# A change to a kernel

A Trainium2 kernel in raw Bass. Each change is traced through the code before it is run; then its result is given, and at the end why.

## The inputs

From the reference program:

~~~python
D_MODEL = 1024
BATCH = 1
SEQ = 1024
DEPTH = 1
GRID_W = 64
CTX_LEN = 256
HY_WIDTH = 512
HY_ORDER = 2
HY_COLS = (HY_ORDER + 1) * HY_WIDTH
S5_WIDTH = 512
S5_GROUP = 16
S5_GROUPS = S5_WIDTH // S5_GROUP
S5_STATE = 64
MIX_WIDTH = HY_WIDTH + S5_WIDTH
IN_COLS = HY_COLS + S5_WIDTH
SHORT_CONV = 3
POS_EMB_DIM = 33
FILTER_WIDTH = 64
FILTER_OUT = HY_ORDER * 2 * HY_WIDTH
DECAY_FAST = 0.3
DECAY_SLOW = 1.5
DECAY_TARGET = 1e-2
N_EXPERTS = 16
EXPERT_FF = 2816
CAPACITY_FACTOR = 2
N_MOD = 6
NORM_EPS = 1e-6
kernel_name = "hybrid_hyena_s5_ec_dit_block"
~~~

The reference program's inputs, by name, type and shape:

~~~text
x: float32 [1, 1024, 1024]
c: float32 [1, 1024]
ctx: float32 [1, 256, 1024]
c_ctx: float32 [1024]
mod_w: float32 [1, 1024, 6144]
mod_b: float32 [1, 6144]
norm1_g: float32 [1, 1024]
norm2_g: float32 [1, 1024]
w_in: float32 [1, 1024, 2048]
w_out: float32 [1, 1024, 1024]
conv_w: float32 [1, 3, 1536]
conv_b: float32 [1, 1536]
hy_w1: float32 [1, 33, 64]
hy_b1: float32 [1, 64]
hy_freq: float32 [1, 2, 64]
hy_w2: float32 [1, 64, 64]
hy_b2: float32 [1, 64]
hy_w3: float32 [1, 64, 2048]
hy_b3: float32 [1, 2048]
hy_bias: float32 [1, 2, 512]
s5_lam_re: float32 [1, 2, 32, 64]
s5_lam_im: float32 [1, 2, 32, 64]
s5_log_step: float32 [1, 2, 32]
s5_b_re: float32 [1, 2, 32, 64, 16]
s5_b_im: float32 [1, 2, 32, 64, 16]
s5_c_re: float32 [1, 2, 32, 16, 64]
s5_c_im: float32 [1, 2, 32, 16, 64]
s5_d: float32 [1, 512]
s5_glu_w: float32 [1, 512, 512]
s5_glu_b: float32 [1, 512]
router_w: float32 [1, 1024, 16]
ex_w_gate: float32 [1, 16, 1024, 2816]
ex_w_up: float32 [1, 16, 1024, 2816]
ex_w_down: float32 [1, 16, 2816, 1024]
final_g: float32 [1024]
~~~

## The kernel

This version passes the check below. Parts that the changes do not touch are left out, as marked.

~~~python
import math
from contextlib import ExitStack
import concourse.bass as bass
import numpy as np
from concourse import mybir
F32 = mybir.dt.float32
F32R = mybir.dt.float32r
I32 = mybir.dt.int32
U32 = mybir.dt.uint32
ALU = mybir.AluOpType
ACT = mybir.ActivationFunctionType
AX = mybir.AxisListType
P = 128
D = 1024
SEQ = 1024
CTX = 256
TOK = CTX + SEQ
KD = D // P
GRID = 64
HY = 512
HQ = HY // P
S5W = 512
NG, NP, NH = 32, 64, 16
PAIRS = NG // 2
T = 8
CH = TOK // T
CCH = CTX // T
XCH = SEQ // T
EPS = 1e-6
NE, FF, CAP = 16, 2816, 128
HALF = SEQ // 2
FEATS, FW = 33, 64
ROUND = 12582912.0
TURN = 6.2831845
INV_TURN = 1.0 / (2.0 * math.pi)
NEXP = 2 * (T + 1)
LAGS = (2 * T - 1) * NH
ROWS = {"c": (0, 8), "c_ctx": (8, 8), "norm1": (16, 8), "conv": (24, 36), "conv_b": (60, 12),
        "d": (72, 4), "glu_b": (76, 4), "mod_b": (80, 16)}
NROWS = 96
def shape_constants():
    low = np.arange(HALF // 2, dtype=np.float64)
    f = np.concatenate([low, HALF - 1 - low])
    tp = np.concatenate([np.arange(0, HALF, 2), np.arange(1, HALF, 2)]).astype(np.float64)
    out = {}
    def tiles(m):
        return m.reshape(4, P, -1).transpose(1, 0, 2)
    def blocks(mats):
        a = np.stack([tiles(m) for m in mats], 1)
        return np.ascontiguousarray(a.reshape(P, 4, 4, 4, P).transpose(3, 0, 1, 2, 4)).astype(np.float32)
    def ang(shift):
        return [2 * np.pi * np.outer(2 * tp + par + shift, f + 0.5) / (2 * SEQ) for par in range(2)]
    quarter = [2 * np.pi * np.outer(4 * low + r, low + 0.5) / (2 * SEQ) for r in range(4)]
    cos, sin = ([fn(a) for a in quarter] for fn in (np.cos, np.sin))
    mats = np.stack([sin[0], sin[2], sin[1], sin[3], cos[1], -cos[3], cos[0], cos[2], cos[1], cos[3], sin[1], -sin[3]])
    mats = mats.reshape(2, 6, 2, P, 2, P).transpose(4, 0, 3, 1, 2, 5)
    out["dft_filter"] = np.ascontiguousarray(mats.reshape(4, P, 6, 2, P)).astype(np.float32)
# ... lines 58 to 64 stand in the diff
    omega = 2.0 * np.pi * t / SEQ
    fr = np.linspace(1e-4, bands - 1, bands)
    out["feats_t"] = np.concatenate([tt[None], np.cos(np.outer(fr, omega)), -np.sin(np.outer(fr, omega))]).astype(np.float32)
    deltas = np.abs(np.linspace(math.log(1e-2) / 0.3, math.log(1e-2) / 1.5, HY))
    out["decay"] = np.ascontiguousarray(np.exp(-np.outer(tt, deltas)).reshape(8, P, HY).transpose(1, 0, 2)).astype(np.float32)
    steps = np.concatenate([np.arange(T + 1), np.arange(T, -1, -1), np.arange(CH)])
    out["steps"] = np.tile(steps.astype(np.float32), (P, 1))
    out["identity"] = np.eye(P, dtype=np.float32)
    return out
class Links:
    def __init__(self, eng, sem):
        self.eng, self.sem, self.n = eng, sem, 0
    def __call__(self, ins):
        self.n += 1
        ins.then_inc(self.sem, 1)
        self.eng.wait_ge(self.sem, self.n)
def bcast(ap, shape):
    return ap.unsqueeze(len(shape) - 1).to_broadcast(shape)
class Core:
    def __init__(self, nc, ctx, ins, consts, out):
        self.nc, self.ctx, self.i, self.c, self.out = nc, ctx, ins, consts, out
        self.base = -(-nc.sbuf_base // 32) * 32
        self.arena = ctx.enter_context(nc.sbuf_tensor("arena", [P, 206 * 256], F32))
        self.ps = ctx.enter_context(nc.psum_tensor("psum", [P, 8, 512], F32))
        a = self.arena
        kb = 256
        def at(first, n, start=0):
            return a[:, int((start + first) * kb):int((start + first) * kb) + int(n * kb)]
        self.at = at
        self.greg = at(0, 32)
        self.x2t = at(32, 16).rearrange("p (q t) -> p q t", q=HQ)
        self.v = at(176, 16).rearrange("p (j c) -> p j c", j=8)
        self.x1 = at(0, 16).rearrange("p (j c) -> p j c", j=8)
        self.spec = at(88, 32).rearrange("p (a f c) -> p a f c", a=4, f=4)
        self.ring = at(120, 32).rearrange("p (s n) -> p s n", s=4)
        self.tmp = at(152, 24)
        self.bc = at(176, 20).rearrange("p (b n) -> p b n", b=5)
        small = at(196, 8)
        self.cols = small[:, 0:NROWS]
        self.mod_cols = small[:, 96:128].rearrange("p (j w) -> p j w", w=2)
        self.ident = small[:, 128:256]
        self.ones = small[:, 256:384]
        self.rstd = small[:, 384:400]
        self.inv_col = small[:, 400:404]
        self.scale1 = small[:, 404:420].rearrange("p (w k) -> p w k", w=2)
        self.gate_t = small[:, 420:436]
        self.idx_t = small[:, 436:452].bitcast(I32)
        self.idx_now = small[:, 452:453].bitcast(U32)
        self.inv_row = small[:, 512:1024]
        self.small = small
        self.extra = small[:, 1024:2048]
        s5p = at(204, 2)
        self.steps = s5p[:, 0:NEXP + CH]
        self.tau8, self.r8 = s5p[:, 192:224], s5p[:, 224:256]
        dram = lambda name, *shape: nc.dram_tensor(name, shape, F32).ap()
        self.s5_in, self.s5_out = dram("scratch_s5_in", 4, P, 2048), dram("scratch_s5_out", 4, P, 2048)
        self.s5_local = dram("scratch_s5_local", PAIRS, 32, LAGS)
        self.G1, self.A2, self.SH2, self.G2, self.FG = range(5)
        self.spec_d = dram("scratch_spec", 2, 4, P, 2048)
        self.mod_d = dram("scratch_mod", 4, D)
        self.x1_d, self.x2_d = dram("scratch_x1", P, 8, HY), dram("scratch_x2", P, HQ, SEQ)
        self.z_u = nc.dram_tensor("scratch_u", (S5W, T, CH), F32).ap()
        self.z_y = nc.dram_tensor("scratch_y", (S5W, T, XCH), F32).ap()
        self.h2 = nc.dram_tensor("scratch_h2", (SEQ, D), F32).ap()
        self.moe = nc.dram_tensor("scratch_moe", (SEQ, D), F32).ap()
        self.stage_sems = []
    def over(self, name, first, n, dtype=F32R):
        return self.nc.alloc_sbuf_tensor_at(name, [P, n * 256], dtype, offset=self.base + first * 1024)[:, :]
    def sem(self, name):
        self.stage_sems.append(self.nc.alloc_semaphore(name=name))
        return self.stage_sems[-1]
    def end_stage(self):
        if self.stage_sems:
            self.nc.clear_and_free_semaphores(self.stage_sems)
            self.nc.all_engine_barrier()
        self.stage_sems = []
def prepare(k):
    nc, ps = k.nc, k.ps
    NC = 2 * PAIRS
    QA = 4
    NU, NSLOT = 24, 3
    tt, ts, stt = nc.vector.tensor_tensor, nc.vector.tensor_scalar, nc.vector.scalar_tensor_tensor
    sd = k.greg.rearrange("p (w j c) -> p w j c", w=2, j=8)
    ring = k.at(32, 16).rearrange("p (s n) -> p s n", s=2)
# ... lines 149 to 153 left out
    half = k.at(64, 4).rearrange("p (w c) -> p w c", w=2)
# ... lines 155 to 181 left out
    par = k.extra
    lt = par[:, 0:96]
    dt, xr, tau = par[:, 96:128], par[:, 128:160], par[:, 160:192]
    m2, q0, q1, w0, w1s = (par[:, 192 + 32 * i:224 + 32 * i] for i in range(5))
    cneg = par[:, 512:1024].rearrange("p (c h) -> p c h", c=NC)
    wmod = k.i["mod_w"].rearrange("l (k p) n -> p (l k) n", p=P)
    loaded, ready, turned, silu, colsd, hload, hmm, hready, sine, sload, rload, spread, sturned, bturned, brawd, ctd, bbd = (
        k.sem("a_" + n) for n in ("rows", "const", "turned", "silu", "cols", "hload", "hmm", "hready", "sine", "sload", "rload", "spread",
                                  "sturned", "bturned", "braw", "ct", "bbar"))
    used, ev, tr, rowput, kload, kmm, kf, absd, summed, asum, accd, amm, afree, sdr, own, pown, hybin = (
        k.sem("a_" + n) for n in ("used", "ev", "tr", "rowput", "kload", "kmm", "kf", "abs", "summed", "asum", "acc", "amm", "afree", "sd", "own", "pown", "hyb"))
    aready, adone, cn, otd, epd, bdd, str_, lmm, sev, put_in, put_out, put_lw = (
        k.sem("s_" + n) for n in ("aready", "adone", "cneg", "ot", "ep", "bd", "tr", "lmm", "ev", "put_in", "put_out", "put_lw"))
    dmm, cp, done = (k.sem("d_" + n) for n in ("mm", "cp", "done"))
    wgot = [k.sem(f"a_w{s}") for s in range(NSLOT)]
    biasin = [k.sem(f"a_bias{s}") for s in range(2)]
    dgot = [k.sem(f"d_got{s}") for s in range(2)]
    sput = [k.sem(f"d_put{s}") for s in range(2)]
    row_banks = (6, 0)
    def table(eng, link, out, q, d, cre, cim, first, sign, s0, s1):
        cols = slice(d * PAIRS + QA * q, d * PAIRS + QA * q + QA)
        e = slice(first[d], first[d] + T)
# ... lines 204 to 216 left out
    with nc.Block() as block:
        @block.sync
        def _(sp):
# ... lines 220 to 222 left out
            def unit(u):
                c4, kk = divmod(u, 8)
# ... lines 225 to 235 left out
            def row_out(c4):
                sp.wait_ge(ev, c4 + 1)
                for g in range(4):
                    r, h = divmod(4 * (c4 - 1) + g, 2)
                    sp.dma_start(k.mod_d[r:r + 1, h * 512:h * 512 + 512], mod_rows[32 * g:32 * g + 1, c4 % 2, :]).then_inc(rowput, 16)
            def dft(h):
                if h >= 2:
                    sp.wait_ge(dmm, 3 * (h - 2) + 3)
                sp.dma_start(ring[:, h % 2, 0:1536], k.c["dft_filter"][h % 4].rearrange("p m k n -> p (m k n)")).then_inc(dgot[h % 2], 16)
            def spec_out(i):
                order, g = divmod(i, 2)
                sp.wait_ge(done, 6 * i + 6)
# ... lines 248 to 341 left out
        def _(pe):
            def unit(u):
                c4, kk = divmod(u, 8)
# ... lines 345 to 374 left out
            def step(i):
                h, s = i // 3, i % 6
                pe.wait_ge(dgot[h % 2], 16 * (h // 2 + 1))
                if i >= 3:
                    pe.wait_ge(done, i - 2)
                m = ring[:, h % 2, 0:1536].rearrange("p (m k n) -> p m k n", m=6, k=2)
# ... lines 381 to 388 left out
            def quarter(q):
                pe.wait_ge(afree, q // 2 + 1)
                pe.wait_ge(epd, q + 1)
                for i in range(4):
                    r, d = divmod(i, 2)
# ... lines 394 to 470 left out
            pe.wait_ge(done, 12)
# ... lines 472 to 492 left out
        def _(act):
# ... lines 494 to 513 left out
            def half_of(i):
                act.wait_ge(dmm, i + 1)
                if i >= 6:
                    act.wait_ge(done, i - 5)
                nc.scalar.activation(half[:, (i // 3) % 2, :], ps[:, 1, :], ACT.Copy).then_inc(cp, 1)
            def quarter(q):
                for i in range(4):
                    r, d = divmod(i, 2)
# ... lines 522 to 570 left out
        def _(dve):
            link = Links(dve, own)
# ... lines 573 to 607 left out
            def even(i):
                h = i // 3
                dve.wait_ge(cp, h + 1)
                if h % 2:
                    dve.wait_ge(summed, 8 * (i // 12) + 7)
                tt(even_p[h % 2], ps[:, 0, :], half[:, h % 2, :], ALU.add)
                tt(even_m[h % 2], ps[:, 0, :], half[:, h % 2, :], ALU.subtract).then_inc(done, 1)
                dve.wait_ge(done, i + 1)
            def odd(i):
# ... lines 617 to 621 left out
                if s == 1:
                    tt(o[:, 1, :], b, even_p[0], ALU.add)
                    tt(o[:, 3, :], b, even_p[0], ALU.subtract).then_inc(done, 1)
                elif s == 2:
                    tt(o[:, 1, :], b, even_m[0], ALU.subtract)
                    tt(o[:, 3, :], b, even_m[0], ALU.add).then_inc(done, 1)
                elif s == 4:
                    tt(o[:, 0, :], even_p[1], b, ALU.add)
                    tt(o[:, 2, :], even_p[1], b, ALU.subtract).then_inc(done, 1)
                else:
                    tt(o[:, 0, :], even_m[1], b, ALU.add)
                    tt(o[:, 2, :], even_m[1], b, ALU.subtract).then_inc(done, 1)
                dve.wait_ge(done, i + 1)
# ... lines 635 to 640 left out
            def diagonals(q):
# ... lines 642 to 645 left out
                for w in range(2):
                    p = slice(NP * w, NP * w + NP)
# ... lines 648 to 780 left out
def mix(k):
    nc, ps = k.nc, k.ps
# ... lines 783 to 811 left out
    array = lambda first: k.at(first, 2.5).rearrange("p (c j) -> p c j", j=CH)
    cs = [(array(first), array(first + 2.5)) for first in (0, 5, 10, 170)]
    t3, t4 = array(15), array(17.5)
    t12 = [(array(first), array(first + 2.5)) for first in (20, 122)]
    bu = [(array(first), array(first + 2.5)) for first in (160, 25)]
    turn_t, dec = array(30), array(32.5)
    uc = [k.at(first, 2.5).rearrange("p (g j) -> p g j", j=CH) for first in (156, 192, 165)]
# ... lines 819 to 822 left out
    got = [k.sem(f"p_x{s}") for s in range(NX)]
    wgot = [k.sem(f"p_w{s}") for s in range(NW)]
    uout = [k.sem(f"p_uout{s}") for s in range(3)]
    x1o, x2o = ([k.sem(f"p_{n}out{q}") for q in range(HQ)] for n in ("x1", "x2"))
    ss, mean, root, inv, norm, tr, ev, hhi, hlo = (k.sem("p_" + n) for n in ("ss", "mean", "root", "inv", "norm", "tr", "ev", "hhi", "hlo"))
    mm, mid, conv, own, whi, wlo, vtr, vev, pre = (k.sem("p_" + n) for n in ("mm", "mid", "conv", "own", "whi", "wlo", "vtr", "vev", "pre"))
    tgot, ogot = k.sem("q_in"), k.sem("q_out")
    ugot = [k.sem(f"q_u{b}") for b in range(3)]
    yput = [k.sem(f"q_put{b}") for b in range(2)]
    smm, sev, angs, angc, sins, omm, oev, scand, std = (k.sem("q_" + n) for n in ("smm", "sev", "angs", "angc", "sins", "omm", "oev", "scan", "std"))
    w_in = k.i["w_in"].rearrange("l (k p) n -> p (l k) n", p=P)
    spans = [slice(0, 512), slice(512, 1024), slice(0, CTX)]
    def columns_of(n):
        return slice(n * P - CTX, n * P - CTX + P) if n >= 2 else slice(n * P, n * P + P)
# ... lines 837 to 840 left out
    with nc.Block() as block:
        @block.sync
        def _(sp):
# ... lines 844 to 848 left out
            def weights(n):
                if n >= NW:
                    sp.wait_ge(mm, last_unit[n - NW] + 1)
# ... lines 852 to 867 left out
            def out_tables(q):
                if q:
                    sp.wait_ge(omm, q)
                else:
                    sp.wait_ge(mm, last_unit[2] + 2)
# ... lines 873 to 929 left out
            sp.dma_start(k.ring[:, 0, :], k.c["dft_signal"][0].rearrange("p m k n -> p (m k n)")).then_inc(pre, 16)
# ... lines 931 to 937 left out
        def _(pe):
# ... lines 939 to 945 left out
            def product(i):
# ... lines 947 to 958 left out
                last.then_inc(mm, 1)
# ... lines 960 to 968 left out
            def states(q):
# ... lines 970 to 975 left out
                for c in range(C):
                    d, a = divmod(c, A)
# ... lines 978 to 991 left out
            def outputs(q):
# ... lines 993 to 996 left out
                for w in range(2):
                    for a in range(A):
                        p = slice(NP * w, NP * w + NP)
# ... lines 1000 to 1026 left out
        def _(act):
# ... lines 1028 to 1036 left out
            def scaled(n):
                act.wait_ge(inv, n // 2 + 1)
# ... lines 1039 to 1045 left out
            def high_part(n):
                act.wait_ge(wgot[n % NW], 16 * (n // NW + 1))
                if n >= NW:
                    act.wait_ge(mm, last_unit[n - NW] + 1)
                nc.scalar.activation(whigh[n % NW], wraw[n % NW], ACT.Copy).then_inc(whi, 1)
            def middle(i):
                n, s = units[i]
                c = chunks[n]
                act.wait_ge(mm, i + 1)
# ... lines 1055 to 1059 left out
                elif 11 <= n < 15:
                    act.wait_ge(x2o[n - 11], 16)
                elif n == 15:
# ... lines 1063 to 1072 left out
            def sines(q):
                cos, sin = cs[q % 4]
# ... lines 1075 to 1153 left out
        def _(dve):
            link = Links(dve, own)
# ... lines 1156 to 1159 left out
            def inverses(ch):
                dve.wait_ge(root, ch + 1)
                nc.vector.reciprocal(rstd(ch), rstd(ch)).then_inc(inv, 1)
# ... lines 1163 to 1184 left out
            def inputs(i):
                n, s = units[i]
                dve.wait_ge(mm, i + 1)
# ... lines 1188 to 1193 left out
            def keep(m):
                q, r = divmod(m, 2)
# ... lines 1196 to 1210 left out
            def angles(q):
                cos, sin = cs[q % 4]
                if q == 3:
                    dve.wait_ge(uout[2], 16)
                for d in range(2):
                    cols = slice(d * PAIRS + A * q, d * PAIRS + A * q + A)
# ... lines 1217 to 1224 left out
            def factors(q):
                for d in range(2):
                    cols = slice(d * PAIRS + A * q, d * PAIRS + A * q + A)
                    link(nc.vector.tensor_copy(dec[:, A * d:A * d + A, :], bcast(k.r8[:, cols], [P, A, CH])))
                link(nc.vector.memset(dec[:, :, 0:1], 0.0))
            def turn_in(q):
                cos, sin = cs[q % 4]
                (bre, bim), (t1, t2) = bu[q % 2], t12[q % 2]
                dve.wait_ge(sins, 2 * q + 2)
                dve.wait_ge(sev, C * (q + 1))
                if q >= 2:
                    dve.wait_ge(omm, q - 1)
                if q == 1:
                    dve.wait_ge(mm, last_unit[2] + 2)
                tt(t1, bre, cos, ALU.mult)
                tt(t3, bim, sin, ALU.mult)
                tt(t2, bim, cos, ALU.mult)
                link(tt(t4, bre, sin, ALU.mult))
                tt(t1, t1, t3, ALU.add)
                link(tt(t2, t2, t4, ALU.subtract))
            def scans(q):
                (bre, bim), (t1, t2) = bu[q % 2], t12[q % 2]
                nc.vector.tensor_tensor_scan(flat(bre), flat(dec), flat(t1), 0.0, ALU.mult, ALU.add)
                nc.vector.tensor_tensor_scan(flat(bim), flat(dec), flat(t2), 0.0, ALU.mult, ALU.add).then_inc(scand, 1)
                dve.wait_ge(scand, q + 1)
            def turn_back(q):
                cos, sin = cs[q % 4]
                (bre, bim), (t1, t2) = bu[q % 2], t12[q % 2]
                tt(t1, bre, cos, ALU.mult)
                tt(t3, bim, sin, ALU.mult)
                tt(t2, bre, sin, ALU.mult)
                link(tt(t4, bim, cos, ALU.mult))
                tt(t1, t1, t3, ALU.subtract)
                tt(t2, t2, t4, ALU.add).then_inc(std, 1)
            means(0)
            inverses(0)
            evacuate(0)
            means(1)
            inverses(1)
            evacuate(1)
            evacuate(2)
            low_part(0)
            evacuate(3)
            means(2)
            inverses(2)
            evacuate(4)
            low_part(1)
            unit(0)
            evacuate(5)
            means(3)
            inverses(3)
            low_part(2)
            unit(1)
            evacuate(6)
            evacuate(7)
            means(4)
            inverses(4)
            unit(2)
            evacuate(8)
            evacuate(9)
            angles(0)
            for i in range(3, 8):
                unit(i)
            angles(1)
            unit(8)
            factors(0)
            angles(2)
            unit(9)
            for q in range(NQ):
                i = 8 + 3 * q
                if q == 0:
                    unit(i + 2)
                    turn_in(q)
                    scans(q)
                    turn_back(q)
                else:
                    turn_in(q)
                    unit(i + 1)
                    scans(q)
                    turn_back(q)
                    unit(i + 2)
                if q + 3 < NQ:
                    angles(q + 3)
                if q + 1 < NQ:
                    factors(q + 1)
                unit(i + 3)
            for i in range(33, len(units)):
# ... lines 1312 to 1318 stand in the diff
    u = k.at(160, 16).rearrange("p (w c) -> p w c", w=8)
    ul = k.at(16, 16).rearrange("p (q n) -> p q n", q=4)
# ... lines 1321 to 1327 stand in the diff
    with nc.Block() as block:
        @block.sync
        def _(sp):
# ... lines 1331 to 1337 stand in the diff
            for f in range(1, 4):
                signal(f)
                spectra(0, f)
            sp.dma_start(k.x1, k.x1_d).then_inc(xgot, 16)
            sp.dma_start(k.x2t, k.x2_d).then_inc(xgot, 16)
            for i in range(4):
                sp.wait_ge(mm, i + 1)
                inverse(i)
                if i:
                    sp.wait_ge(done, i)
                    spectra(1, i - 1)
            sp.wait_ge(done, 4)
            spectra(1, 3)
            for par in range(2):
                sp.wait_ge(inv, 4 * par + 4)
                signal(2 * par)
                signal(2 * par + 1)
            sp.wait_ge(fin, 8)
            sp.dma_start(k.yl, k.z_y.rearrange("(q p) t j -> p q (t j)", p=P)).then_inc(ygot, 16)
            for q in range(4):
                sp.dma_start(ul[:, q, :].rearrange("p (t j) -> p t j", t=T), k.z_u[q * P:(q + 1) * P, :, CCH:CH]).then_inc(ygot, 16)
            for i in range(4):
                sp.wait_ge(mm, i + 5)
                inverse(i)
            for n, row in enumerate((k.G1, k.SH2, k.A2, k.G2)):
                sp.dma_start(k.bc[:, row, :], k.mod_d[n:n + 1, :].to_broadcast([P, D])).then_inc(rgot, 16)
            sp.dma_start(k.bc[:, k.FG, :], k.i["final_g"].rearrange("(a n) -> a n", a=1).to_broadcast([P, D])).then_inc(rgot, 16)
            sp.wait_ge(done, 8)
            sp.dma_start(k.wo, k.i["w_out"].rearrange("l (q p) n -> p (l q) n", p=P)).then_inc(wgot, 16)
            sp.dma_start(k.gw, k.i["s5_glu_w"].rearrange("l (q p) n -> p (l q) n", p=P)).then_inc(ggot, 16)
            sp.dma_start(norm2, k.i["norm2_g"].to_broadcast([P, D])).then_inc(rgot, 16)
            sp.wait_ge(ggot, 16)
        @block.tensor
        def _(pe):
            def forward(order, f, mats):
                m = k.ring[:, f, :].rearrange("p (m k n) -> p m k n", m=4, k=4)
                for mat in mats:
# ... lines 1375 to 1396 stand in the diff
                for f in range(4):
# ... lines 1398 to 1404 stand in the diff
                        pe.wait_ge(fin, 8)
# ... lines 1406 to 1428 stand in the diff
                for f in range(4):
                    i = 4 * order + f
                    act.wait_ge(mm, i + 1)
                    if i >= 2:
                        act.wait_ge(done, i - 1)
                    b = bank(order, f)
                    nc.scalar.activation(half[:, f % 2, 0, :], ps[:, b + 1, :], ACT.Copy)
                    nc.scalar.activation(half[:, f % 2, 1, :], ps[:, b + 3, :], ACT.Copy).then_inc(cp, 1)
            for q in range(4):
                act.wait_ge(pre, q + 1)
                nc.scalar.activation(k.yl[:, q, :], k.yl[:, q, :], ACT.Gelu_apprx_tanh).then_inc(gel, 1)
            act.wait_ge(wgot, 16)
            act.wait_ge(inv, 12)
            for kk in (3, 0, 1):
                nc.scalar.activation(k.w_high[kk], k.wo[:, kk, :], ACT.Copy).then_inc(whi, 1)
            for q in range(4):
                act.wait_ge(fin, 13 + q)
                nc.scalar.activation(k.x_high[q], k.x2t[:, q, :], ACT.Copy).then_inc(xhi, 1)
        @block.vector
        def _(dve):
            link = Links(dve, own)
            tt = nc.vector.tensor_tensor
            def combine(order, f):
                i = 4 * order + f
                dve.wait_ge(cp, i + 1)
                dve.wait_ge(sgot[f], 16 * order + 16)
                b = bank(order, f)
                co, so = half[:, f % 2, 0, :], half[:, f % 2, 1, :]
                re, um, reb, umb = (u[:, i, :] for i in range(4))
# ... lines 1458 to 1464 stand in the diff
                    tt(t0, a, kre, ALU.mult)
                    tt(t1, m, kim, ALU.mult)
                    tt(t2, m, kre, ALU.mult)
                    link(tt(t3, a, kim, ALU.mult))
                    tt(a, t0, t1, ALU.add)
# ... lines 1470 to 1481 stand in the diff
                tt(t0, re, um, ALU.add)
                tt(t1, umb, reb, ALU.add)
                tt(t2, re, um, ALU.subtract)
                link(tt(t3, umb, reb, ALU.subtract))
                tt(re, t0, t1, ALU.add)
                tt(um, t2, t3, ALU.add)
                tt(reb, t3, t2, ALU.subtract)
                link(tt(umb, t0, t1, ALU.subtract))
                for a, m in enumerate((re, um, reb, umb)):
                    last = nc.vector.scalar_tensor_tensor(gp[:, a, :], m, root, gm[:, a, :], ALU.mult, ALU.add)
                link(last)
                for a, m in enumerate((re, um, reb, umb)):
                    last = nc.vector.scalar_tensor_tensor(gm[:, a, :], m, -root, gm[:, a, :], ALU.mult, ALU.add)
                last.then_inc(done, 1)
                dve.wait_ge(done, i + 1)
            def gated(n):
                par, tile = divmod(n, 4)
                dve.wait_ge(inv, 9 + n)
                o = k.x2t[:, tile, :].rearrange("p (q e r) -> p r e q", e=2, r=2)[:, par]
                nc.vector.scalar_tensor_tensor(o, ps[:, bank(1, 0) + n % 4, :].rearrange("p (e q) -> p e q", e=2), k.inv_col[:, tile:tile + 1], o, ALU.mult, ALU.mult).then_inc(fin, 1)
            def low_weights(i, kk):
                dve.wait_ge(whi, i + 1)
                tt(k.w_low[kk], k.wo[:, kk, :], k.w_high[kk].bitcast(F32), ALU.subtract).then_inc(wlo, 1)
            def low_rows(q):
                dve.wait_ge(xhi, q + 1)
                tt(k.x_low[q], k.x2t[:, q, :], k.x_high[q].bitcast(F32), ALU.subtract).then_inc(xlo, 1)
            for f in range(4):
                combine(0, f)
            dve.wait_ge(xgot, 32)
            for n in range(8):
                dve.wait_ge(inv, n + 1)
                tt(k.v[:, n, :], ps[:, n % 4, :], k.x1[:, n, :], ALU.mult).then_inc(fin, 1)
            for f in range(4):
                combine(1, f)
            dve.wait_ge(ygot, 80)
            r = ROWS["d"][0]
            for q in range(4):
                nc.vector.scalar_tensor_tensor(k.yl[:, q, :], ul[:, q, :], k.cols[:, r + q:r + q + 1], k.yl[:, q, :], ALU.mult, ALU.add).then_inc(pre, 1)
            for n in range(4):
                gated(n)
            dve.wait_ge(rgot, 96)
            nc.vector.scalar_tensor_tensor(k.bc[:, k.A2, :], k.bc[:, k.A2, :], 1.0, norm2, ALU.add, ALU.mult)
            for i, kk in enumerate((3, 0, 1)):
                low_weights(i, kk)
            gated(4)
            gated(5)
            low_rows(0)
            gated(6)
            low_rows(1)
            gated(7)
            low_rows(2)
            low_rows(3)
def output_and_route(k):
    nc, ps = k.nc, k.ps
    NR = 2 * NE
    yl, gw, wo = k.yl, k.gw, k.wo
    y5 = k.at(56, 16).rearrange("p (q n) -> p q n", q=4)
    sg = k.at(72, 8).rearrange("p (s n) -> p s n", s=4)
    x2 = k.x2v
    x_high, x_low, w_high, w_low = k.x_high, k.x_low, k.w_high, k.w_low
    y_high, y_low = ([k.over(f"g_y{n}{q}", at + 4 * q, 4) for q in range(4)] for n, at in (("high", 16), ("low", 56)))
    h2 = k.at(48, 8).rearrange("p (s n) -> p s n", s=2)
    h2t = k.extra
    free = k.small[:, 512:1024]
    rw = free[:, 0:128].rearrange("p (k e) -> p k e", k=KD)
    lg = free[:, 128:256].rearrange("p (m e) -> p m e", m=8)
    red, sums = free[:, 256:288], free[:, 288:304].rearrange("p (m h) -> p m h", h=2)
    upper = free[:, 304:304 + 4 * NE].rearrange("p (n e) -> p n e", n=4)
    aff = k.at(124, 2)[0:NR, :]
    vals, vrev = (k.at(128 + i, 1)[0:NR, 0:CAP] for i in range(2))
    idx = k.at(130, 1)[0:NR, 0:CAP].bitcast(U32)
    idf, irev = (k.at(131 + i, 1)[0:NR, 0:CAP] for i in range(2))
    column = lambda m: (m % 4) * NR + (m // 4) * NE
    yhi, ylo, whi, wlo = (k.sem("g_" + n) for n in ("yhi", "ylo", "whi", "wlo"))
    mm, sig, fin, got, omm, own, xg = (k.sem("g_" + n) for n in ("mm", "sig", "fin", "got", "omm", "own", "x"))
    rgot, ss, mean, rt, hh, tr, tev, lmm, ex, exd, atr, ftr, spilled, sel_in = (
        k.sem("r_" + n) for n in ("load", "ss", "mean", "sqrt", "h2", "tr", "tev", "lmm", "ex", "exp", "atr", "ftr", "spilled", "sel"))
    put = [k.sem(f"r_put{s}") for s in range(2)]
    with nc.Block() as block:
        @block.sync
        def _(sp):
# ... lines 1563 to 1565 left out
            sp.wait_ge(mm, 8)
# ... lines 1567 to 1581 left out
        def _(act):
            nc.scalar.activation(w_high[2], wo[:, 2, :], ACT.Copy).then_inc(whi, 1)
            r = ROWS["glu_b"][0]
            for n in range(8):
                q, h = divmod(n, 2)
                act.wait_ge(mm, n + 1)
                if n >= 4:
                    act.wait_ge(fin, n - 3)
                nc.scalar.activation(sg[:, n % 4, :], ps[:, n % 4, :], ACT.Sigmoid, bias=k.cols[:, r + q:r + q + 1]).then_inc(sig, 1)
            for q in range(4):
                act.wait_ge(fin, 2 * q + 2)
                nc.scalar.activation(y_high[q], y5[:, q, :], ACT.Copy).then_inc(yhi, 1)
                nc.scalar.activation(w_high[4 + q], wo[:, 4 + q, :], ACT.Copy).then_inc(whi, 1)
            def squares(n):
                m, h = divmod(n, 2)
# ... lines 1597 to 1625 left out
        def _(pe):
            def products(n, tiles):
                m, h = divmod(n, 2)
                t, f = slice(m * P, (m + 1) * P), slice(h * 512, (h + 1) * 512)
                for kk in tiles:
# ... lines 1631 to 1650 left out
            for n in range(8):
                q, h = divmod(n, 2)
# ... lines 1653 to 1656 left out
                last.then_inc(mm, 1)
# ... lines 1658 to 1683 left out
        def _(dve):
            link = Links(dve, own)
            for n in range(8):
                q, h = divmod(n, 2)
# ... lines 1688 to 1690 left out
                nc.vector.tensor_tensor(o, sg[:, n % 4, :].rearrange("p (t j) -> p t j", t=4), a, ALU.mult).then_inc(fin, 1)
# ... lines 1692 to 1695 left out
            def residual(n):
                m, h = divmod(n, 2)
# ... lines 1698 to 1701 left out
                else:
                    dve.wait_ge(fin, 8)
# ... lines 1704 to 1710 left out
            def normed(m):
# ... lines 1712 to 1717 left out
                else:
                    dve.wait_ge(mm, 8)
# ... lines 1720 to 1738 left out
            for i in range(CAP // 8):
                s = slice(8 * i, 8 * i + 8)
# ... lines 1741 to 1750 left out
            nc.vector.tensor_scalar(ib, both[:, 3, 1], float(HALF), None, ALU.add)
            link(nc.vector.tensor_copy(ia, both[:, 2, 0]))
            first = upper[:, 3]
            link(nc.vector.tensor_tensor(first, va, both[:, 1, 1], ALU.is_ge))
            nc.vector.tensor_tensor(k.gate_t, va, both[:, 1, 1], ALU.max)
            link(nc.vector.tensor_tensor(ia, ia, ib, ALU.subtract))
            link(nc.vector.tensor_tensor(ia, ia, first, ALU.mult))
            link(nc.vector.tensor_tensor(ia, ia, ib, ALU.add))
            link(nc.vector.tensor_copy(k.idx_t, ia))
class Weights:
    chunks = [(0, 1024), (1024, 1024), (2048, FF - 2048)]
    NCW = len(chunks)
    FT = FF // P
    KH = KD // 2
    NS, NHI = 6, 3
    DOWN = 4 * NCW
    tiles = [min(4, FF // P - 4 * d) for d in range(-(-FF // 512))]
    UNITS = DOWN + len(tiles)
    def __init__(self, k):
        assert self.UNITS % self.NS == 0 and self.UNITS % self.NHI == 0
        self.raw = [k.over(f"w_raw{s}", 16 * s, 16, F32) for s in range(self.NS)]
        self.got = [k.ctx.enter_context(k.nc.semaphore(f"e_got{s}")) for s in range(self.NS)]
        self.gate_up = [k.i[n].rearrange("l e (k p) f -> l e p k f", p=P) for n in ("ex_w_gate", "ex_w_up")]
        self.down = [k.i["ex_w_down"][:, :, 512 * d:512 * d + P * t, :].rearrange("l e (p f) n -> l e p f n", p=P) for d, t in enumerate(self.tiles)]
    def elements(self, n):
        return self.KH * self.chunks[n // 4][1] if n < self.DOWN else self.tiles[n - self.DOWN] * D
    def load(self, eng, e, n):
# ... lines 1778 to 1783 left out
        else:
            d = n - self.DOWN
            src = self.down[d][0, bass.ds(e, 1)].rearrange("e p f n -> p (e f) n")
            dst = self.raw[s][:, 0:w].rearrange("p (f n) -> p f n", f=self.tiles[d])
        eng.dma_start(dst, src).then_inc(self.got[s], 16)
def experts(k):
    nc, ps = k.nc, k.ps
    wt = k.weights
    chunks, KH, NCW, FT, NS, NHI, UNITS, DOWN, tiles = wt.chunks, wt.KH, wt.NCW, wt.FT, wt.NS, wt.NHI, wt.UNITS, wt.DOWN, wt.tiles
# ... lines 1793 to 1802 left out
    at_cols = lambda c: slice(chunks[c][0], chunks[c][0] + chunks[c][1])
# ... lines 1804 to 1807 left out
    used, hi_done, lo_done, idxr, gat, xtr, xev, silu, amul, atr, ahi, alo, yev, put, spared = (
        k.sem("e_" + n) for n in ("used", "high", "low", "idx", "gather", "xtr", "xev", "silu", "amul", "atr", "ahi", "alo", "yev", "put", "spared"))
    xhi = k.sem("e_xhi")
# ... lines 1811 to 1818 left out
    with nc.Block() as block:
        @block.sync
        def _(sp):
            def loads(e, first):
                for n in range(first, UNITS):
# ... lines 1824 to 1856 left out
        def _(pe):
# ... lines 1858 to 1862 left out
            def transpose_act(e, c):
# ... lines 1864 to 1866 left out
                for d in (2 * c, 2 * c + 1):
                    t = tiles[d]
# ... lines 1869 to 1872 left out
            def products(e, last_e):
                pe.wait_ge(xev, e + 1)
                for n in range(UNITS):
                    pe.wait_ge(lo_done, e * UNITS + n + 1)
                    h, l = high[n % NHI], low[n % NS]
                    if n < DOWN:
# ... lines 1879 to 1881 left out
                        for kl in range(KH):
                            kk = KH * (n % 2) + kl
                            x = slice(kk * P, (kk + 1) * P)
                            for b in range(2):
                                n0, n1 = 512 * b, min(512 * (b + 1), w)
                                f = slice(kl * w + n0, kl * w + n1)
# ... lines 1888 to 1891 left out
                    else:
# ... lines 1893 to 1896 left out
                        for i in range(tiles[d]):
                            f = 4 * d + i
                            a = slice(f * P, (f + 1) * P)
                            for x, m, first in ((at_h, h, True), (at_h, l, False), (at_l, h, False)):
                                for half in range(2):
                                    last = nc.tensor.matmul(ps[:, 6 + half, :], x[:, a], m[:, i * D + half * 512:i * D + (half + 1) * 512],
                                                            start=f == 0 and first, stop=f == FT - 1 and x is at_l)
# ... lines 1904 to 1913 left out
        def _(act):
# ... lines 1915 to 1922 left out
            def step(e, last_e):
                for n in range(UNITS):
                    if n + 2 < UNITS:
                        high_part(e, n + 2)
                    elif not last_e:
# ... lines 1928 to 1945 left out
        def _(dve):
# ... lines 1947 to 1953 left out
            def step(e, last_e):
                for n in range(UNITS):
                    if n + 1 < UNITS:
                        low_part(e, n + 1)
                    elif not last_e:
# ... lines 1959 to 1979 left out
def finish(k):
# ... lines 1981 to 1984 left out
    ss, mean, rt, put, own = (k.sem("z_" + n) for n in ("ss", "mean", "sqrt", "put", "own"))
    outd, got = k.sem("z_out"), [k.sem(f"z_load{m}") for m in range(8)]
    with nc.Block() as block:
# ... lines 1988 to 2005 left out
        def _(dve):
            link = Links(dve, own)
# ... lines 2008 to 2034 left out
def kernel(**inputs):
# ... lines 2036 to 2041 left out
    for name in _INS:
        a = _np.ascontiguousarray(inputs[name])
# ... lines 2044 to 2048 left out
    out = nc.dram_tensor("out", (1, SEQ, D), _mybir.dt.float32, kind="ExternalOutput").ap()
# ... lines 2050 to 2052 left out
~~~

## The check

Each version is built for the chip and then run in the instruction-level simulator with its race detector on. The run must end, and the outputs must be finite and agree with the reference within bounds. A version can fail by a data race, a semaphore race, a deadlock, NaN or inf, wrong values, a read of memory that it has not written, or a refusal by the build. The simulator fills memory that was never written with NaN and refuses most reads of bytes that still belong to an earlier tile. The race detector takes semaphore waits and drains, with what follows from them, as order. Queue order serves between TensorE's matmuls and transposes, except in the row-tile case below; on another engine it does not order a compute instruction's write after an earlier compute instruction's read, whatever the distance. It also counts as data races, when nothing orders them, two engines on one PSUM bank and 32-partition quadrant, reads included; two matmuls from different row tiles of one tiling mode into one bank and quadrant; and two Pool instructions in which different Q7 cores both read or both write the same 16 partitions, the cores being counted from each operand's start partition. A wait on an engine's compute instruction covers its earlier compute instructions. Most reads of SBUF or PSUM bytes last written under another tensor's name are refused, padding included.

## Change 1, to the kernel above

~~~diff
--- before.py
+++ after.py
@@ -58,7 +58,7 @@
     even, odd = ang(0.5)
     out["dft_signal"] = blocks([np.cos(even), np.cos(odd), np.sin(even), np.sin(odd)])
     inv = [fn(a).T / SEQ for a in (even, odd) for fn in (np.cos, np.sin)]
-    out["dft_inverse"] = np.ascontiguousarray(np.stack([m[:HALF // 2].reshape(2, P, HALF).transpose(1, 0, 2) for m in inv])).astype(np.float32)
+    out["dft_inverse"] = np.ascontiguousarray(np.stack([tiles(m)[:, (0, 1, 3), :] for m in inv])).astype(np.float32)
     t = np.concatenate([np.arange(r, SEQ, 4) for r in range(4)])
     tt = np.linspace(0.0, 1.0, SEQ, dtype=np.float32)[t].astype(np.float64)
     bands = (FEATS - 1) // 2
@@ -1312,7 +1312,7 @@
                 unit(i)
 def long_convs(k):
     nc, ps = k.nc, k.ps
-    g = k.at(48, 32).rearrange("p (e a f c) -> p e a f c", e=2, a=4, f=2)
+    g = k.at(48, 32).rearrange("p (w e a c) -> p w e a c", w=2, e=2, a=4)
     tile_of = (0, 2, 1, 3)
     root = math.sqrt(0.5)
     half = k.at(152, 8).rearrange("p (b w c) -> p b w c", b=2, w=2)
@@ -1321,7 +1321,7 @@
     norm2 = k.at(168, 4)
     ring = [k.sem(f"l_ring{s}") for s in range(4)]
     sgot = [k.sem(f"l_spec{f}") for f in range(4)]
-    mm, cp, own, done, inv, fin = (k.sem("l_" + n) for n in ("mm", "cp", "own", "done", "inv", "fin"))
+    mm, cp, read, own, done, inv, fin = (k.sem("l_" + n) for n in ("mm", "cp", "read", "own", "done", "inv", "fin"))
     xgot, rgot, ygot, wgot, ggot, pre, gel, whi, wlo, xhi, xlo = (k.sem("l_" + n) for n in ("x", "rows", "y", "w", "gw", "pre", "gelu", "whi", "wlo", "xhi", "xlo"))
     def bank(order, f):
         return 4 * ((f + order) % 2)
@@ -1331,7 +1331,7 @@
             def signal(f):
                 sp.dma_start(k.ring[:, f, :], k.c["dft_signal"][tile_of[f]].rearrange("p m k n -> p (m k n)")).then_inc(ring[f], 16)
             def inverse(i):
-                sp.dma_start(k.ring[:, i, 0:1024], k.c["dft_inverse"][i].rearrange("p k n -> p (k n)")).then_inc(ring[i], 16)
+                sp.dma_start(k.ring[:, i, 0:1536], k.c["dft_inverse"][i].rearrange("p k n -> p (k n)")).then_inc(ring[i], 16)
             def spectra(order, f):
                 sp.dma_start(k.spec[:, :, f, :], k.spec_d[order, tile_of[f]].rearrange("p (a c) -> p a c", a=4)).then_inc(sgot[f], 16)
             spectra(0, 0)
@@ -1375,22 +1375,25 @@
                     for kk in range(4):
                         last = nc.tensor.matmul(ps[:, bank(order, f) + mat, :], m[:, mat, kk, :], k.v[:, 4 * (mat % 2) + kk, :], start=kk == 0, stop=kk == 3)
                 return last
-            def backward(order, n, pairs, halves=(0, 1)):
+            def backward(order, n, kks):
                 par, tile = divmod(n, 4)
                 o = ps[:, bank(order, 0) + n % 4, :]
-                for e in halves:
-                    if order == 0 and e != tile // 2:
-                        continue
+                e, h = divmod(tile, 2)
+                first = order
+                for kk in kks:
                     for cs in range(2):
-                        m = k.ring[:, 2 * par + cs, 0:1024].rearrange("p (k n) -> p k n", k=2)
-                        for pair in pairs:
-                            a, b = m[:, pair, 256 * e:256 * e + 256], g[:, e, 2 * par + cs, pair, :]
-                            start, stop = cs + pair == 0, cs + pair == 2
-                            if order == 0:
-                                h = tile % 2
-                                last = nc.tensor.matmul(o, a[:, h * P:(h + 1) * P], b, start=start, stop=stop)
-                            else:
-                                last = nc.tensor.matmul(o[:, 256 * e:256 * e + 256], b[:, tile * P:(tile + 1) * P], a, start=start, stop=stop)
+                        m = k.ring[:, 2 * par + cs, 0:1536].rearrange("p (k n) -> p k n", k=3)[:, kk]
+                        a = 2 * par + cs
+                        start, stop = kk == first and cs == 0, kk + cs == 3
+                        if order == 0:
+                            b = g[:, 0, e, a, :] if kk == 0 else g[:, 1, kk - 1, a, :]
+                            last = nc.tensor.matmul(o, m[:, tile * P:(tile + 1) * P], b, start=start, stop=stop)
+                        elif kk == 0:
+                            for half in range(2):
+                                t = slice(256 * half, 256 * half + 256)
+                                last = nc.tensor.matmul(o[:, t], g[:, 0, half, a, tile * P:(tile + 1) * P], m[:, t], start=False, stop=False)
+                        else:
+                            last = nc.tensor.matmul(o, g[:, 1, kk - 1, a, tile * P:(tile + 1) * P], m, start=start, stop=stop)
                 return last
             for order in range(2):
                 loads = 16 * (2 * order)
@@ -1398,7 +1401,7 @@
                     if order or f:
                         pe.wait_ge(ring[f], loads + 16 if f or not order else 32)
                     if f >= 2:
-                        pe.wait_ge(done, 4 * order + f - 1)
+                        pe.wait_ge(read, 4 * order + f - 1)
                     if order == 1 and f == 0:
                         pe.wait_ge(fin, 4)
                         forward(order, f, (0, 2))
@@ -1406,23 +1409,23 @@
                         forward(order, f, (1, 3)).then_inc(mm, 1)
                     else:
                         forward(order, f, (0, 1, 2, 3)).then_inc(mm, 1)
-                pe.wait_ge(done, 4 * order + 3)
                 pe.wait_ge(ring[0], loads + 16)
                 pe.wait_ge(ring[1], loads + 32)
+                pe.wait_ge(read, 4 * order + 3)
+                pe.wait_ge(done, 4 * order + 2 + order)
                 for n in range(4):
-                    backward(order, n, (0,), (n // 2,) if order == 0 else (0,))
+                    backward(order, n, (order,))
+                pe.wait_ge(done, 4 * order + 3)
+                for n in range(4):
+                    backward(order, n, (1 - order,))
                 pe.wait_ge(done, 4 * order + 4)
                 for n in range(4):
-                    if order == 0:
-                        backward(order, n, (1,)).then_inc(inv, 1)
-                    else:
-                        backward(order, n, (1,), (0,))
-                        backward(order, n, (0, 1), (1,)).then_inc(inv, 1)
+                    backward(order, n, (2,)).then_inc(inv, 1)
                 pe.wait_ge(ring[2], loads + 32)
                 pe.wait_ge(ring[3], loads + 32)
                 for n in range(4, 8):
                     pe.wait_ge(fin, 8 * order + n - 3)
-                    backward(order, n, (0, 1)).then_inc(inv, 1)
+                    backward(order, n, (order, 1 - order, 2)).then_inc(inv, 1)
         @block.scalar
         def _(act):
             for order in range(2):
@@ -1458,7 +1461,8 @@
                 tt(re, ps[:, b, :], co, ALU.add)
                 tt(umb, ps[:, b, :], co, ALU.subtract)
                 tt(um, ps[:, b + 2, :], so, ALU.add)
-                link(tt(reb, ps[:, b + 2, :], so, ALU.subtract))
+                tt(reb, ps[:, b + 2, :], so, ALU.subtract).then_inc(read, 1)
+                dve.wait_ge(read, i + 1)
                 for bar, (a, m) in enumerate(((re, um), (reb, umb))):
                     kre, kim = k.spec[:, 2 * bar, f, :], k.spec[:, 2 * bar + 1, f, :]
                     t0, t1, t2, t3 = (u[:, 4 + i, :] for i in range(4))
@@ -1470,12 +1474,13 @@
                     link(tt(m, t2, t3, ALU.subtract))
                 if order == 1 and f == 0:
                     dve.wait_ge(inv, 8)
-                gp, gm = g[:, 0, :, f // 2, :], g[:, 1, :, f // 2, :]
-                if f % 2 == 0:
-                    tt(gm[:, 0, :], re, umb, ALU.add)
-                    tt(gm[:, 1, :], um, reb, ALU.add)
-                    tt(gm[:, 2, :], re, umb, ALU.subtract)
-                    tt(gm[:, 3, :], um, reb, ALU.subtract).then_inc(done, 1)
+                gp, gm = g[:, 0, 0], g[:, 0, 1]
+                if f != 1:
+                    to = gm if f == 0 else g[:, 1, f - 2]
+                    tt(to[:, 0, :], re, umb, ALU.add)
+                    tt(to[:, 1, :], um, reb, ALU.add)
+                    tt(to[:, 2, :], re, umb, ALU.subtract)
+                    tt(to[:, 3, :], um, reb, ALU.subtract).then_inc(done, 1)
                     dve.wait_ge(done, i + 1)
                     return
                 t0, t1, t2, t3 = (u[:, 4 + i, :] for i in range(4))
~~~

### Trace

1. Hunks in order.
- `dft_inverse` changes from two 128-row blocks to three, `tiles(m)[:, (0, 1, 3), :]`, shape (4, 128, 3, 512).
- `g` is regrouped as (w e a c).
- A semaphore `l_read` is added.
- `inverse` loads 1536 elements per ring slot.
- `backward` walks `kks`, with new slices and new start/stop flags.
- The wait of `forward` for f >= 2 moves from `done` to `read`. The backward groups get new waits.
- `combine` increments `read` where it used a link. Tiles f=2 and f=3 are stored unfolded.

2. Shapes. `at(48, 32)` holds 8192 elements, and 8192/(2·2·4) gives c = 512. `g[:, 0, e, a, :]` is the folded pair and `g[:, 1, f - 2]` holds [4, 512]. A ring slot is 8192/4 = 2048 elements, so 0:1536 fits. The index tuple in the middle of three axes keeps the axis order, giving (128, 3, 512) per matrix, and flattening gives 1536. The parameter declaration of the constants is left out; its first dimension of 4 is unchanged.

3. Does each kk meet its own frequencies? `tile_of = (0, 2, 1, 3)`: f=0 is tile 0 (0..127), f=1 is tile 2 (511..384), f=2 is tile 1 (128..255), f=3 is tile 3 (383..256). The table rows are tiles 0, 1, 3. kk=0 takes the fold of f=0 and f=1. kk=1 takes `g[:, 1, 0]` = f=2, tile 1. kk=2 takes `g[:, 1, 1]` = f=3, tile 3. All agree.

4. Is the unfolded formula valid for the mirrored tile 3? Let G0=re+umb, G1=um+reb, G2=re-umb, G3=um-reb. The retained fold for a mirrored tile forms G0+G1, G0-G1, G3-G2, G2+G3, each times root. For frequency 512-(f+.5), parity 0, the angle is π·tp+π/4-θ. At even tp, G0·cos+G1·sin = root[(G0+G1)cosθ+(G0-G1)sinθ], which is that fold. Parity 1 has 3π/4: G2·cos+G3·sin = root[(G3-G2)cosθ+(G2+G3)sinθ], also that fold. So G0..G3 is the direct form for mirrored tiles too, provided the table row holds the mirrored frequency itself. Tile 3 of `m` does, since f is built with `HALF - 1 - low`. The values hold.

5. Signs of the halves. `gp, gm = g[:, 0, 0], g[:, 0, 1]`; the plus root goes to even tp (columns 0..255), the minus root to odd tp. In order 0, `e, h = divmod(tile, 2)`: tiles 0 and 1 read e=0 with columns 0..255, tiles 2 and 3 read e=1. In order 1, `half` picks the same pair for t = 0:256 and 256:512. Both match.

6. Accumulation flags. Order 0: first=0, start at kk=0 cs=0, stop at kk=2 cs=1, sequence 0, 1, 2. Order 1: first=1, so kk=1 cs=0 starts over all 512 columns, kk=0 adds into both halves with start=False, and kk=2 stops. For n=4..7 the tuple is (0,1,2) or (1,0,2), with the same start. One start covers the whole bank and all 128 partitions before any add. The four open groups of n=0..3 lie in four different banks, so by the Trainium skill's PSUM page no start clears another group's bits. The loop variable `half` is local to `backward`, so the buffer name elsewhere is unharmed.

7. Could the earlier forward overwrite a bank still being read? The combine of index i reads banks b and b+2 in four `tt`s; the last carries `.then_inc(read, 1)`. DVE first waited `cp >= i+1`, so ScalarE's reads of b+1 and b+3 are covered as well. Forward f=2, order 0, waits read >= 1, which is i=0, banks 0-3. f=3 waits read >= 2, banks 4-7. In order 1, f=2 waits read >= 5 (i=4, banks 4-7) and f=3 waits read >= 6 (i=5, banks 0-3). All name the right reader. At order 1, f=0 writes banks 4-7 after fin >= 4, which DVE raises after combine(0,3). f=1 writes banks 0-3 after fin >= 8, and those `fin` instructions were the last readers.

8. Backward banks. Order 0 writes 0-3; the last reader is combine f=2, read 3 = `4 * order + 3`. Order 1 writes 4-7; the last reader is i=6, read 7. DVE and ScalarE then read the other four banks for f=3, so no bank is shared. n=4..7 still wait `fin` 1..4 and 9..12 for the evacuation of the same bank.

9. Operands of backward. Order 0: done >= 2 covers f=0 and f=1, needed by kk=0; done >= 3 covers f=2 for kk=1; done >= 4 covers f=3 for kk=2. Order 1: done >= 4+2+1 = 7 for kk=1, the fold ready at 6, kk=2 at 8. No read precedes its write.

10. May DVE overwrite `g` during reads? In order 0, f=2 and f=3 write w=1 while TensorE reads w=0 or the earlier e; they are disjoint. In order 1 the first write to `g` is behind `dve.wait_ge(inv, 8)`, after every order 0 product. The in-place `gm` update follows `link(last)`.

11. DVE neighbours. The removed link after `reb` is replaced by `dve.wait_ge(read, i + 1)`, so the following multiplications see all four results. Only that instruction increments `read`, one per combine, so the counts are 1..8. DVE waits on the final 8, so no increment stays open at the clear. The f=2 and f=3 return waits done >= i+1 before the next combine rewrites `u`. `half` is guarded by ScalarE's `done >= i - 1`, still one `done` per combine.

12. Ring slots. `inverse(i)` follows mm >= i+1 or i+5, so the signal matrix in slot i has been read. Ring[0]: inverse at 16, then signal 32, inverse 48 = loads+16. Ring[1]: 16, 32, 48, 64 = loads+32. Signals for order 1 wait inv 4 and 8, after the last reads of slots 0,1 and 2,3. Those counts are unchanged.

13. Does anything else occupy columns 1024:1536 of a slot while inverses live there? The placements of `k.wo`, `k.gw`, `k.w_high` and `k.x_high` are left out. `w_high` waits inv >= 12, when slots 0 and 1 are finished; slots 2 and 3 are read until inv 16. `x_high` starts at fin 13. If one of these lay in the upper part of slot 2 or 3, a race would follow; no printed line shows it.

14. Deadlock. TensorE now waits the ring before `read`. SyncE's inverse(1) needs only mm >= 2, already issued. Its `done >= 1` wait needs combine 0 alone. Combine f=3 needs cp and mm 4, issued before backward. In order 1, the inverses come after inv 8, fin 8 and mm 5..8, all produced before the backward waits. No cycle appears.

15. Weighing. The algebra, flags, banks and counts close. The riskiest new access is TensorE's earlier forward write, closed by `pe.wait_ge(read, 4 * order + f - 1)` with DVE's preceding cp wait. The residual doubt is the hidden placement around slots 2 and 3. The forecast is a pass.

Verdict before the run: it passes the check (chance of passing: 87 in 100).

### Result

The version passed the check. It also gave the right result on a Trainium2 chip.

## Why change 1 passed

A near version failed with a data race:

~~~text
PsumBankConflict: PSUM bank conflict (core 0): PE WRITE(psum) and the earlier Activation READ(psum) both use PSUM bank 1, partitions 0-31, and nothing orders them: the earlier instruction is Activation instruction #246 and engine PE is only synchronized with Activation instructions through #245.
Prior Instruction I-5031 : ACT Activation wait:S[l_done]>=1 out=[dt.float32@arena_set+38912:[[52736, 128], [1, 512]]] in=[dt.float32@psum_set+512:[[4096, 128], [1, 512]], 0, 1, 0] func=ActivationFunctionType.Copy 
[cut]
~~~

From that version to this one:

~~~diff
--- before.py
+++ after.py
@@ -1412,4 +1412,5 @@
                 pe.wait_ge(ring[0], loads + 16)
                 pe.wait_ge(ring[1], loads + 32)
+                pe.wait_ge(read, 4 * order + 3)
                 pe.wait_ge(done, 4 * order + 2 + order)
                 for n in range(4):
~~~

The first backward products were moved ahead of the third combine's store. For order 0 `pe.wait_ge(done, 4 * order + 2 + order)` asks only for 2, which is enough for the operands: the fold of f=0 and f=1. The output banks need more. f=2 uses banks 0-3 (`bank(0, 2)` is 0), and so does `backward(0, n, (0,))`.

`pe.wait_ge(read, 4 * order + 3)` asks for 3. DVE raises that after `dve.wait_ge(cp, i + 1)` with i=2, so it covers ScalarE's copies out of banks 1 and 3 and DVE's reads of banks 0 and 2.

The near version lacked only this line. Its message names an Activation read of bank 1 with `wait:S[l_done]>=1`. That is ScalarE's `done >= i - 1` at i=2, the copy of `ps[:, b + 1, :]`. The TensorE write is then likely n=1 of order 0. The old `done` wait of 3 had protected this bank. In order 1 the `done` wait is already 7, so the added line is redundant there.

The rule is in the check, and the Trainium skill's PSUM page says such a pair raises `PSUM_COLLISION`. The near version on a chip: not run.

The trace in hindsight. The forecast was right. Step 8 decides it: read 3 for banks 0-3 and read 7 for banks 4-7, with step 7 supplying the cp wait that carries ScalarE's reads. Step 9 separates the operand count (done >= 2) from the bank count. The recount of the fold, the flags, `read` 1..8, `fin` 1..4 and 9..12, and ring counts 48 and 64 agrees. Step 15 ranks the forward write as riskiest; the near version broke in the first group of backward products, at the write of bank 1, which step 8 had closed. Step 13 rested on left-out placements; the pass settles that no race was found around slots 2 and 3, and the chip run gave the right result.

To carry over. When a matmul group is started earlier because its operands are ready, check separately that every engine's last read of its output PSUM banks, the ScalarE copies included, is covered by a wait.
